# A change to a kernel

A Trainium2 kernel in raw Bass. Each change is traced through the code before it is run; then its result is given, and at the end why.

## The inputs

From the reference program:

~~~python
D_MODEL = 1024
BATCH = 1
SEQ = 1024
DEPTH = 2
CHUNK = 64
N_EVEN = (DEPTH + 1) // 2
N_ODD = DEPTH // 2
A_HEADS = 8
A_KV_HEADS = 2
A_HEAD_DIM = 64
A_WINDOW = 128
A_WIN_CHUNKS = A_WINDOW // CHUNK
ROPE_THETA = 10000.0
B_HEADS = 4
B_HEAD_DIM = 128
B_CONV = 4
NORM_EPS = 1e-6
C_WIDTH = D_MODEL
C_HEADS = 4
C_BLOCK = C_WIDTH // C_HEADS
C_CONV = 4
C_EXP = 8.0
N_GROUPS = 4
EXPERTS_PER_GROUP = 8
N_EXPERTS = N_GROUPS * EXPERTS_PER_GROUP
TOP_K_INNER = 2
D_EXPERT = 512
MOE_BLOCK = 128
DN_ALPHA = (2.0 * DEPTH) ** 0.25
DN_BETA = (8.0 * DEPTH) ** -0.25
LN_EPS = 1e-5
A_Q = A_HEADS * A_HEAD_DIM
A_KV = A_KV_HEADS * A_HEAD_DIM
B_W = B_HEADS * B_HEAD_DIM
HYB_IN = A_Q + 2 * A_KV + 4 * B_W + 2 * B_HEADS
HYB_MIX = A_Q + B_W
HYB_SPLITS = [A_Q, A_Q + A_KV, A_Q + 2 * A_KV, A_Q + 2 * A_KV + 3 * B_W,
              A_Q + 2 * A_KV + 4 * B_W, A_Q + 2 * A_KV + 4 * B_W + B_HEADS]
kernel_name = "hybrid_swa_deltanet_rglru_hmoe"
F32 = jnp.float32
~~~

The reference program's inputs, by name, type and shape:

~~~text
x: float32 [1, 1024, 1024]
positions: int32 [1, 1024]
hyb_w_in: float32 [1, 1024, 2824]
hyb_sinks: float32 [1, 8]
hyb_conv_w: float32 [1, 4, 1536]
hyb_a_log: float32 [1, 4]
hyb_dt_bias: float32 [1, 4]
hyb_norm_g: float32 [1, 128]
hyb_w_out: float32 [1, 1024, 1024]
rec_w_in: float32 [1, 1024, 2048]
rec_conv_w: float32 [1, 4, 1024]
rec_conv_b: float32 [1, 1024]
rec_w_a: float32 [1, 4, 256, 256]
rec_b_a: float32 [1, 1024]
rec_w_x: float32 [1, 4, 256, 256]
rec_b_x: float32 [1, 1024]
rec_lambda: float32 [1, 1024]
rec_w_out: float32 [1, 1024, 1024]
moe_rg_w: float32 [2, 1024, 4]
moe_rg_b: float32 [2, 4]
moe_re_w: float32 [2, 1024, 32]
moe_re_b: float32 [2, 32]
moe_w_gate: float32 [2, 32, 1024, 512]
moe_w_up: float32 [2, 32, 1024, 512]
moe_w_down: float32 [2, 32, 512, 1024]
ln_g: float32 [2, 2, 1024]
ln_b: float32 [2, 2, 1024]
~~~

## The kernel

This version passes the check below. Parts that the changes do not touch are left out, as marked.

~~~python
from contextlib import ExitStack
import numpy as np
import concourse.bass as bass
from concourse import mybir
from concourse.alu_op_type import AluOpType as ALU
ACT = mybir.ActivationFunctionType
F32 = mybir.dt.float32
F32R = mybir.dt.float32r
I32 = mybir.dt.int32
AX = mybir.AxisListType.X
P = 128
SEQ = 1024
D = 1024
NT = SEQ // P
KC = D // P
# ... lines 16 to 32 left out
PIECES = 6
PIECE = 2048
# ... lines 35 to 37 left out
N_QK = 5
# ... lines 39 to 86 left out
def program(nc, a, out, stop=None):
    ctx = ExitStack()
    with ctx:
        def sb(name, shape, dt=F32, scope=ctx):
            return scope.enter_context(nc.sbuf_tensor(name, shape, dt))
        def sb_both(name, shape, scope=ctx):
            with ExitStack() as passing:
                plain = sb(name, shape, scope=passing)
            return plain, sb(name + "_r", shape, F32R, scope=scope)
# ... lines 96 to 105 left out
        ps = ctx.enter_context(nc.psum_tensor("ps", [P, 8, HALF], F32))
        h, h_r = sb_both("h", [P, NT, D])
        hT, hT_r = sb_both("hT", [P, KC, SEQ])
        cst = sb("cst", [P, N_CONST])
        rows = sb("rows", [P, N_ROW])
        gates = sb("gates", [P, 2, NT])
# ... lines 112 to 114 left out
        m = Machine(nc, a, sb, sb_both, sem, ps, h, h_r, hT, hT_r, cst, rows, gates, src_idx, dst_idx, ctl, h_dram, y_dram)
# ... lines 116 to 140 left out
class Machine:
    def __init__(self, nc, a, sb, sb_both, sem, ps, h, h_r, hT, hT_r, cst, rows, gates, src_idx, dst_idx, ctl, h_dram, y_dram):
        self.nc, self.a, self.sb, self.sem = nc, a, sb, sem
        self.sb_both, self.h_r, self.hT_r = sb_both, h_r, hT_r
        self.ps, self.h, self.hT, self.cst, self.rows = ps, h, hT, cst, rows
        self.gates, self.src_idx, self.dst_idx, self.ctl = gates, src_idx, dst_idx, ctl
# ... lines 147 to 160 left out
def hybrid(m):
    nc, a, sb, sem = m.nc, m.a, m.sb, m.sem
    scope = ExitStack()
    with scope:
        z = sb("z", [P, NT, HALF], scope=scope)
        bkq = sb("bkq", [P, 2, B_HEADS, SEQ], scope=scope)
        vb, vb_r = m.sb_both("vb", [P, NT, B_HEADS, P], scope=scope)
# ... lines 168 to 177 left out
def project(m, qT, kT, v_tok, z, bkq, vb, vb_r, beta, g_raw):
    nc, a, sb, sem, ps, hT = m.nc, m.a, m.sb, m.sem, m.ps, m.hT
    scope = ExitStack()
    with scope:
        w_vs, w_vs_r = m.sb_both("w_vs", [P, KC, P + 8], scope=scope)
        w_z = sb("w_z", [P, KC, HALF], scope=scope)
        w_ch, w_lo = m.sb_both("w_ch", [P, 2, KC, P], scope=scope)
# ... lines 185 to 191 left out
        LATER = 9
        w_hi = lambda n: (w_hi_first if n < LATER else w_hi_later)[:, n % 2]
# ... lines 194 to 203 left out
        proj, evac, post, fin = sem("projected"), sem("evacuated"), sem("posted"), sem("finished")
        conv, silu = sem("convolved"), sem("activated")
        s_dve, s_act, rooted = sem("proj_dve"), sem("proj_act"), sem("proj_rooted")
# ... lines 207 to 209 left out
        with nc.Block() as block:
            @block.sync
            def _(sp):
# ... lines 213 to 220 left out
                for n in range(N_CH):
                    if n >= 2:
                        sp.wait_ge(proj, 2 * NT + n - 1)
                    sp.dma_start(w_ch[:, n % 2], a["w_ch"][n]).then_inc(s_w[n % 2], 16)
            @block.tensor
            def _(pe):
                pe.wait_ge(s_wv, 16)
                pe.wait_ge(s_x, 64)
                for g in range(2 * NT):
# ... lines 230 to 233 left out
                    if g >= 4:
                        pe.wait_ge(evac, g - 3)
                    for c in range(KC):
                        mm = pe.matmul(ps[:, g % 4, 0:n], hT[:, c, t * P:(t + 1) * P], w[:, c, :],
                                       start=(c == 0), stop=(c == KC - 1))
                    mm.then_inc(proj, 1)
                def main(n):
                    pe.wait_ge(w_split, n + 1)
                    pe.wait_ge(evac, 2 * NT if n < 2 else 2 * NT + n - 1)
                    for c in range(KC):
                        if n == 0:
                            pe.wait_ge(x_split, c + 1)
                        for u in range(2):
                            cols = slice(u * HALF, (u + 1) * HALF)
                            mm = three(pe, ps[:, 2 * (n % 2) + u, :], (w_hi(n)[:, c, :], w_lo[:, n % 2, c, :]),
                                       (x_hi[c][:, cols], x_lo[:, c, cols]), c == 0, c == KC - 1)
                    mm.then_inc(proj, 1)
                def after(n):
                    if n == 0:
                        pe.wait_ge(s_in, 64)
                    if n < N_QK:
                        pe.wait_ge(evac, 2 * NT + n + 1)
                    else:
                        pe.wait_ge(silu, n - N_QK + 1)
                    if n >= 2:
                        pe.wait_ge(fin, n - 1)
                    b = 4 + 2 * (n % 2)
                    if n < 13:
                        lhs = m.c(C_PERM) if n < N_QK else m.c(C_ONES)
                        for u in range(2):
                            rhs = (raw[:, n % 2, CONV - 1 + u * HALF:CONV - 1 + (u + 1) * HALF] if n < N_QK
                                   else sq[:, n % 2, u * HALF:(u + 1) * HALF])
                            mm = pe.matmul(ps[:, b + u, :], lhs, rhs, start=True, stop=True)
                    else:
                        for t in range(NT):
                            mm = pe.transpose(ps[:, b + t // 4, (t % 4) * P:(t % 4 + 1) * P],
                                              sq[:, n % 2, t * P:(t + 1) * P], m.c(C_ID))
                    mm.then_inc(post, 1)
                for n in range(N_CH):
                    main(n)
                    if n:
                        after(n - 1)
                after(N_CH - 1)
            @block.scalar
            def _(act):
                steps = Steps(act, s_act)
                def take_w(n):
                    act.wait_ge(s_w[n % 2], 16 * (n // 2 + 1))
                    if n >= LATER:
                        act.wait_ge(fin, N_QK)
                    act.activation(w_hi(n), w_ch[:, n % 2], ACT.Copy).then_inc(w_taken, 1)
                act.wait_ge(s_x, 64)
                for c in range(KC - 1):
                    act.activation(x_hi[c], hT[:, c, :], ACT.Copy).then_inc(x_taken, 1)
                for g in range(2 * NT):
                    t = g % NT
                    if g == NT:
                        act.wait_ge(proj, NT)
                        act.activation(x_hi[KC - 1], hT[:, KC - 1, :], ACT.Copy).then_inc(x_taken, 1)
                        take_w(0)
                        take_w(1)
                    act.wait_ge(proj, g + 1)
                    if g < NT:
                        steps.link(act.activation(v_tok[:, t, :], ps[:, g % 4, 0:P], ACT.Copy))
                        act.activation(small[:, t, :], ps[:, g % 4, P:P + 8], ACT.Copy).then_inc(evac, 1)
                    else:
                        act.activation(z[:, t, :], ps[:, g % 4, :], ACT.Silu).then_inc(evac, 1)
                act.wait_ge(ang, 1)
                act.activation(sin, sin, ACT.Sin).then_inc(trig, 1)
                act.activation(cos, cos, ACT.Sin).then_inc(trig, 1)
                act.wait_ge(evac, NT)
                act.activation(beta[:], small[:, :, 0:4], ACT.Sigmoid).then_inc(soft_out, 1)
                act.wait_ge(soft_in, 1)
                act.activation(soft[:, 1, :], soft[:, 1, :], ACT.Exp, scale=-1.0).then_inc(soft_out, 1)
                act.wait_ge(s_in, 64)
                act.activation(soft[:, 5, 0:4], m.rows[:, R_ALOG:R_ALOG + 4], ACT.Exp).then_inc(soft_out, 1)
                act.wait_ge(zero, 1)
                def root(n):
                    act.wait_ge(post, n + 1)
                    act.wait_ge(fin, n)
                    act.activation(tmp.rearrange("p (u f) -> p u f", u=2), ps[:, 4 + 2 * (n % 2):6 + 2 * (n % 2), :],
# ... lines 315 to 324 stand in the diff
                        act.wait_ge(conv, n - N_QK + 1)
                        if n < 13:
                            kq, i = (1, n - N_QK) if n < 9 else (0, n - 9)
                            steps.link(act.activation(bkq[:, kq, i, :], acc, ACT.Silu))
# ... lines 329 to 336 stand in the diff
                steps.link(v.memset(eps[:], NORM_EPS))
                v.memset(raw[:, :, 0:CONV - 1], 0.0).then_inc(zero, 1)
                v.wait_ge(s_in, 64)
                turns, angle = raw[:, 0, CONV - 1:], raw[:, 1, CONV - 1:]
                steps.link(v.tensor_copy(sin, pos))
                steps.link(v.tensor_scalar(angle, sin, m.c(C_INV, 1), None, ALU.mult))
                two_pi = 2.0 * np.pi
                p1 = 6.28125
                p2 = float(np.float32(np.round((two_pi - p1) * 2 ** 20) / 2 ** 20))
                p3 = float(np.float32(two_pi - p1 - p2))
                magic = float(1.5 * 2 ** 23)
                for k, dst in enumerate((sin, cos)):
                    steps.link(v.tensor_scalar(turns, angle, float(np.float32(1.0 / two_pi)), 0.25 * k, ALU.mult, ALU.add))
                    steps.link(v.tensor_scalar(turns, turns, magic, None, ALU.add))
                    steps.link(v.tensor_scalar(turns, turns, magic, None, ALU.subtract))
                    steps.link(v.scalar_tensor_tensor(dst, turns, -p1, angle, ALU.mult, ALU.add))
                    steps.link(v.scalar_tensor_tensor(dst, turns, -p2, dst, ALU.mult, ALU.add))
                    steps.link(v.scalar_tensor_tensor(dst, turns, -p3, dst, ALU.mult, ALU.add))
                    if k:
                        steps.link(v.tensor_scalar(dst, dst, float(np.pi / 2), None, ALU.add))
                    last = v.tensor_scalar(dst, dst, PI, -PI, ALU.min, ALU.max)
                    if k:
                        last.then_inc(ang, 1)
                    else:
                        steps.link(last)
                v.wait_ge(evac, NT)
                x = soft[:, 0, :]
                dt_row = m.rows[:, None, R_DT:R_DT + 4].to_broadcast([P, NT, 4])
                steps.link(v.tensor_tensor(x.rearrange("p (t f) -> p t f", f=4), small[:, :, 4:8], dt_row, ALU.add))
                steps.link(v.tensor_scalar(soft[:, 2, :], x, -1.0, None, ALU.mult))
                v.tensor_tensor(soft[:, 1, :], x, soft[:, 2, :], ALU.max).then_inc(soft_in, 1)
                v.wait_ge(soft_out, 3)
                log1p_steps(v, steps, soft[:, 1, :], soft[:, 1, :], soft[:, 2, :], soft[:, 3, :], soft[:, 4, :])
                steps.link(v.scalar_tensor_tensor(x, x, 0.0, soft[:, 1, :], ALU.max, ALU.add))
                rate = soft[:, 5:6, 0:4].to_broadcast([P, NT, 4])
                steps.link(v.tensor_tensor(g_raw[:], x.rearrange("p (t f) -> p t f", f=4), rate, ALU.mult))
                steps.link(v.tensor_scalar(g_raw[:], g_raw[:], -1.0, None, ALU.mult))
                def split_w(n):
                    v.wait_ge(w_taken, n + 1)
                    take_low(v, w_lo[:, n % 2], w_ch[:, n % 2], w_hi(n)).then_inc(w_split, 1)
                split_w(0)
                split_w(1)
                v.wait_ge(proj, 2 * NT)
                for c in range(KC):
                    v.wait_ge(x_taken, c + 1)
                    take_low(v, x_lo[:, c, :], hT[:, c, :], x_hi[c]).then_inc(x_split, 1)
                v.wait_ge(evac, 2 * NT)
                v.wait_ge(trig, 2)
                def finish_tile(n):
                    v.wait_ge(post, n + 1)
                    both = ps[:, 4 + 2 * (n % 2):6 + 2 * (n % 2), :]
                    halves = lambda x: x.rearrange("p (u f) -> p u f", u=2)
                    if n < N_QK:
                        dst = qT[:, n, :] if n < 4 else kT[:]
                        steps.link(v.tensor_tensor(dst, raw[:, n % 2, CONV - 1:], cos, ALU.mult))
                        steps.link(v.tensor_tensor(halves(tmp), both, halves(sin), ALU.mult))
                        v.tensor_tensor(dst, dst, tmp, ALU.add).then_inc(fin, 1)
                    elif n < 13:
                        kq, i = (1, n - N_QK) if n < 9 else (0, n - 9)
                        v.wait_ge(rooted, n - N_QK + 1)
                        steps.link(v.reciprocal(tmp, tmp))
                        v.scalar_tensor_tensor(bkq[:, kq, i, :], tmp, P ** -0.5 if kq else 1.0, bkq[:, kq, i, :],
                                               ALU.mult, ALU.mult).then_inc(fin, 1)
                    else:
                        i = n - 13
                        v.tensor_tensor(vb[:, :, i, :], both.rearrange("p u (t f) -> p (u t) f", f=P),
                                        beta[:, :, i:i + 1].to_broadcast([P, NT, P]), ALU.mult).then_inc(fin, 1)
                for n in range(N_CH):
                    if n >= N_QK:
                        i = n - N_QK
                        v.wait_ge(evac, 2 * NT + n + 1)
                        if i:
                            v.wait_ge(silu, i)
                        steps.link(v.tensor_scalar(acc, raw[:, n % 2, 0:SEQ], conv_w[:, i, 0:1], None, ALU.mult))
                        for k in range(1, CONV):
                            ins = v.scalar_tensor_tensor(acc, raw[:, n % 2, k:k + SEQ], conv_w[:, i, k:k + 1], acc,
                                                         ALU.mult, ALU.add)
                            if k < CONV - 1:
                                steps.link(ins)
                        ins.then_inc(conv, 1)
# ... lines 417 to 422 left out
    nc, sb, sem, ps, hT = m.nc, m.sb, m.sem, m.ps, m.hT
    scope = ExitStack()
# ... lines 425 to 559 left out
def delta_net(m, z, bkq, vb, beta, g_raw):
    nc, sb, sem, ps, hT = m.nc, m.sb, m.sem, m.ps, m.hT
    scope = ExitStack()
    H, L = B_HEADS, LEVELS
    with scope:
# ... lines 565 to 577 left out
        bank = lambda b: ps[:, b, :].rearrange("p (h w) -> p h w", w=P)
# ... lines 579 to 590 left out
        with nc.Block() as block:
# ... lines 592 to 715 left out
                            if l == 0:
                                v.wait_ge(x_out, lv(t, l))
                                steps.link(v.tensor_tensor(T[:, j], mat(C_ID), X[:, j], ALU.subtract))
                                ins = v.tensor_tensor(TT[:, j], mat(C_ID), bank(4 * j + 2), ALU.subtract)
                            else:
                                if l < L - 1:
                                    steps.link(v.tensor_tensor(T[:, j], T[:, j], bank(4 * j + 1), ALU.subtract))
                                ins = v.tensor_tensor(TT[:, j], TT[:, j], bank(4 * j + 2), ALU.subtract)
                            ins.then_inc(t_out, 1)
                    for t in ts:
                        j = t % 2
                        v.wait_ge(p1_mm, t + 1)
                        v.tensor_tensor(v_new[:, j], u[:, j], bank(4 * j + 1), ALU.subtract).then_inc(v_out, 1)
                        v.wait_ge(o_mm, t + 1)
                        for hd in range(H):
                            ins = v.scalar_tensor_tensor(state[:, hd], state[:, hd], expg[:, j, hd, P - 1:P],
                                                         ps[:, 4 * j + 3, hd * P:(hd + 1) * P], ALU.mult, ALU.add)
                        ins.then_inc(s_out, 1)
                    for t in ts:
                        j = t % 2
                        v.wait_ge(rms_out, t + 1)
                        steps.link(v.reciprocal(ms[:, j], ms[:, j]))
                        steps.link(v.tensor_tensor(o[:, j], bank(4 * j + 2), col(ms[:, j]), ALU.mult))
                        norm_g = m.rows[:, None, R_NORM:R_NORM + P].to_broadcast([P, H, P])
                        steps.link(v.tensor_tensor(o[:, j], o[:, j], norm_g, ALU.mult))
                        v.tensor_tensor(o[:, j], o[:, j], z[:, t, :].rearrange("p (h w) -> p h w", w=P),
                                        ALU.mult).then_inc(y_out, 1)
            @block.scalar
            def _(act):
                steps = Steps(act, s_act)
                act.wait_ge(gc_out, 1)
                act.activation(bg[:], Gc[:], ACT.Exp).then_inc(bg_exp, 1)
                for pair in range(NT // 2):
                    ts = (2 * pair, 2 * pair + 1)
                    for t in ts:
                        j = t % 2
                        act.wait_ge(diff, t + 1)
                        act.activation(expg[:, j], bank(4 * j), ACT.Exp)
                        act.activation(kgs[:, j], kgs[:, j], ACT.Exp)
                        act.activation(decay[:, j], decay[:, j], ACT.Exp).then_inc(expd, 1)
                    for t in ts:
                        j = t % 2
                        act.wait_ge(uw_mm, t + 1)
                        act.activation(u[:, j], bank(4 * j + 3), ACT.Copy)
                        act.activation(wT[:, j], bank(4 * j), ACT.Copy).then_inc(uw_out, 1)
                    for t in ts:
                        j = t % 2
                        act.wait_ge(o_mm, t + 1)
                        for hd in range(H):
                            ins = act.activation(junk[:, j, hd], ps[:, 4 * j + 2, hd * P:(hd + 1) * P], ACT.Square,
                                                 accum_out=ms[:, j, hd:hd + 1])
                        ins.then_inc(squared, 1)
                    for t in ts:
                        j = t % 2
                        act.wait_ge(squared, t + 1)
                        act.activation(ms[:, j], ms[:, j], ACT.Sqrt, scale=1.0 / P, bias=eps[:, 0:1]).then_inc(rms_out, 1)
                    for t in ts:
                        act.wait_ge(y_turned, t + 1)
                        act.activation(hT[:, 4:8, span(t)], bank(4 * (t % 2)), ACT.Copy).then_inc(y_done, 1)
            @block.gpsimd
            def _(pool):
                for pair in range(NT // 2):
                    ts = (2 * pair, 2 * pair + 1)
                    for t in ts:
                        j = t % 2
                        pool.wait_ge(expd, t + 1)
                        pool.tensor_tensor(decay[:, j], decay[:, j], mat(C_UTRI), ALU.mult).then_inc(masked, 1)
                    for l in range(L):
                        for t in ts:
                            j = t % 2
                            pool.wait_ge(at_out, t + 1)
                            if l:
                                pool.wait_ge(x_mm, lv(t, l - 1))
                            pool.tensor_tensor(CT[:, j], AT[:, j], mat(C_LEVEL + l * P), ALU.mult).then_inc(ct_out, 1)
                        if l == 0:
                            for t in ts:
                                j = t % 2
                                pool.tensor_tensor(qg[:, j], bkq[:, 1, :, span(t)], expg[:, j], ALU.mult).then_inc(qg_out, 1)
def recurrent(m):
    nc, a, sb, sem, ps, hT = m.nc, m.a, m.sb, m.sem, m.ps, m.hT
# ... lines 796 to 804 stand in the diff
        rate = sb("rate", [P, 6, KC], scope=scope)
        gate = sb("gelu", [P, KC, SEQ], scope=scope)
        xr = sb("xr", [P, KC, SEQ], scope=scope)
        raw = gate[:, 5:KC, :].rearrange("p c s -> p (c s)")[:, 0:2 * (CONV - 1 + SEQ)].rearrange("p (j s) -> p j s", j=2)
        s_vec, s_ax, s_w = sem("vec_in"), sem("ax_in"), [sem(f"rw_in{j}") for j in range(2)]
        proj, evac, conv, zero = sem("r_proj"), sem("r_evac"), sem("r_conv"), sem("r_zero")
        s_dve, ax_mm, ax_out, decays, scanned = sem("r_dve"), sem("ax_mm"), sem("ax_out"), sem("r_decays"), sem("scanned")
        x_taken, x_split, w_taken, w_split = (sem(x) for x in ("rx_taken", "rx_split", "rw_taken", "rw_split"))
        lam_in, lam_exp, rate_out, rooted, prepared = (sem(x) for x in ("lam_in", "lam_exp", "rate_out", "rooted", "prepared"))
        N = 2 * KC
        with nc.Block() as block:
            @block.sync
            def _(sp):
                sp.dma_start(vec[:], a["rec_vec"]).then_inc(s_vec, 16)
                for n in range(N):
                    if n >= 2:
                        sp.wait_ge(proj, n - 1)
                    sp.dma_start(w_ch[:, n % 2], a["rec_w_ch"][n]).then_inc(s_w[n % 2], 16)
                    if n == 3:
                        sp.dma_start(w_ax[:], a["w_ax"]).then_inc(s_ax, 16)
            @block.tensor
            def _(pe):
                for n in range(N):
                    j = n % 2
                    pe.wait_ge(w_split, n + 1)
                    if n >= 2:
                        pe.wait_ge(evac, n - 1)
                    for c in range(KC):
                        if n == 0:
                            pe.wait_ge(x_split, c + 1)
                        for hf in range(2):
                            cols = slice(hf * HALF, (hf + 1) * HALF)
                            mm = three(pe, ps[:, 2 * j + hf, :], (w_hi[:, j, c, :], w_lo[:, j, c, :]),
                                       (x_hi[:, c, cols], x_lo[:, c, cols]), c == 0, c == KC - 1)
                    mm.then_inc(proj, 1)
                pe.wait_ge(s_ax, 16)
                for c in range(KC):
                    hd, q = c // 2, c % 2
# ... lines 843 to 853 stand in the diff
            def _(act):
                def take_w(n):
                    act.wait_ge(s_w[n % 2], 16 * (n // 2 + 1))
                    act.activation(w_hi[:, n % 2], w_ch[:, n % 2], ACT.Copy).then_inc(w_taken, 1)
                take_w(0)
                for c in range(KC):
                    act.activation(x_hi[:, c, :], hT[:, c, :], ACT.Copy).then_inc(x_taken, 1)
                take_w(1)
                act.wait_ge(lam_in, 1)
                act.activation(rate[:, 1, :], rate[:, 1, :], ACT.Exp, scale=-1.0).then_inc(lam_exp, 1)
                act.wait_ge(zero, 1)
                for n in range(N):
                    act.wait_ge(proj, n + 1)
                    src = ps[:, 2 * (n % 2):2 * (n % 2) + 2, :]
                    if n < KC:
                        if n >= 2:
                            act.wait_ge(conv, n - 1)
                        act.activation(raw[:, n % 2, CONV - 1:].rearrange("p (u f) -> p u f", u=2), src,
                                       ACT.Copy).then_inc(evac, 1)
                    else:
                        if n == KC + 5:
                            act.wait_ge(conv, KC)
                        act.activation(gate[:, n - KC, :].rearrange("p (u f) -> p u f", u=2), src,
                                       ACT.Gelu_apprx_tanh).then_inc(evac, 1)
# ... lines 878 to 898 stand in the diff
                v.memset(raw[:, :, 0:CONV - 1], 0.0).then_inc(zero, 1)
                def split_w(n):
                    v.wait_ge(w_taken, n + 1)
                    take_low(v, w_lo[:, n % 2], w_ch[:, n % 2], w_hi[:, n % 2]).then_inc(w_split, 1)
                split_w(0)
                for c in range(KC):
                    v.wait_ge(x_taken, c + 1)
                    take_low(v, x_lo[:, c, :], hT[:, c, :], x_hi[:, c, :]).then_inc(x_split, 1)
                split_w(1)
                v.wait_ge(s_vec, 16)
                lam = vec[:, 7, :]
                steps.link(v.tensor_scalar(rate[:, 0, :], lam, -1.0, None, ALU.mult))
                v.tensor_tensor(rate[:, 1, :], lam, rate[:, 0, :], ALU.max).then_inc(lam_in, 1)
                v.wait_ge(lam_exp, 1)
                log1p_steps(v, steps, rate[:, 1, :], rate[:, 1, :], rate[:, 2, :], rate[:, 3, :], rate[:, 4, :])
                steps.link(v.scalar_tensor_tensor(rate[:, 0, :], rate[:, 0, :], 0.0, rate[:, 1, :], ALU.max, ALU.add))
                steps.link(v.tensor_scalar(rate[:, 0, :], rate[:, 0, :], 8.0, None, ALU.mult))
                v.tensor_scalar(rate[:, 5, :], rate[:, 0, :], -1.0, None, ALU.mult).then_inc(rate_out, 1)
                for n in range(KC):
                    v.wait_ge(evac, n + 1)
                    dst = xr[:, n, :]
                    steps.link(v.tensor_scalar(dst, raw[:, n % 2, 0:SEQ], vec[:, 0, n:n + 1], vec[:, 4, n:n + 1],
                                               ALU.mult, ALU.add))
                    for k in range(1, CONV):
                        ins = v.scalar_tensor_tensor(dst, raw[:, n % 2, k:k + SEQ], vec[:, k, n:n + 1], dst,
                                                     ALU.mult, ALU.add)
                        if k < CONV - 1:
                            steps.link(ins)
                    ins.then_inc(conv, 1)
                    split_w(n + 2)
                for n in range(KC, N - 2):
                    split_w(n + 2)
                v.wait_ge(conv, KC)
# ... lines 932 to 944 stand in the diff
                        v.tensor_tensor(hT[:, c, :], gate[:, c, :], hc, ALU.mult).then_inc(scanned, 1)
def three(pe, out, lhs, rhs, start, stop):
    pe.matmul(out, lhs[0], rhs[0], start=start, stop=False)
    pe.matmul(out, lhs[0], rhs[1], start=False, stop=False)
    return pe.matmul(out, lhs[1], rhs[0], start=False, stop=stop)
def take_low(v, low, whole, high):
    return v.tensor_tensor(low, whole, high.bitcast(F32), ALU.subtract)
class LayerNorm:
    def __init__(self, m, name, scope, g_row, b_row):
        self.h, self.g_row, self.b_row = m.h, g_row, b_row
        self.stats = m.sb(f"{name}_stats", [P, 2, 17], scope=scope)
        self.eps = m.sb(f"{name}_eps", [P, 1], scope=scope)
        self.varied, self.rooted, self.scaled, self.normed, self.gained, self.ready = (
            m.sem(f"{name}_{x}") for x in ("varied", "rooted", "scaled", "normed", "gained", "ready"))
    def statistics(self, v, steps, t):
        x, st = self.h[:, t, :], self.stats[:, t % 2]
        v.bn_stats(st[:, 0:6], x[:, 0:HALF])
        steps.link(v.bn_stats(st[:, 6:12], x[:, HALF:]))
        v.bn_aggr(st[:, 12:14], st[:, 0:12]).then_inc(self.varied, 1)
    def root(self, act, t):
        st = self.stats[:, t % 2]
        act.wait_ge(self.varied, t + 1)
        act.activation(st[:, 14:15], st[:, 13:14], ACT.Sqrt, bias=self.eps[:, 0:1]).then_inc(self.rooted, 1)
    def scale(self, v, steps, t):
        st = self.stats[:, t % 2]
        v.wait_ge(self.rooted, t + 1)
        steps.link(v.reciprocal(st[:, 15:16], st[:, 14:15]))
        v.scalar_tensor_tensor(st[:, 16:17], st[:, 12:13], -1.0, st[:, 15:16], ALU.mult, ALU.mult).then_inc(self.scaled, 1)
    def normalise(self, act, t):
        x, st = self.h[:, t, :], self.stats[:, t % 2]
        act.wait_ge(self.scaled, t + 1)
        act.activation(x, x, ACT.Identity, scale=st[:, 15:16], bias=st[:, 16:17]).then_inc(self.normed, 1)
    def gain(self, v, t):
        v.wait_ge(self.normed, t + 1)
        v.tensor_tensor(self.h[:, t, :], self.h[:, t, :], self.g_row, ALU.mult).then_inc(self.gained, 1)
    def shift(self, pool, t):
        pool.wait_ge(self.gained, t + 1)
        pool.tensor_tensor(self.h[:, t, :], self.h[:, t, :], self.b_row, ALU.add).then_inc(self.ready, 1)
def out_projection(m, layer, raw, landed):
    nc, a, sb, sem, ps, h, hT = m.nc, m.a, m.sb, m.sem, m.ps, m.h, m.hT
    scope = ExitStack()
    n_ = lambda x: f"{x}_o{layer}"
    with scope:
        w_out, w_lo = m.sb_both(n_("w_out"), [P, KC, D], scope=scope)
        w_hi = sb(n_("w_out_hi"), [P, KC, D], F32R, scope=scope)
        y_hi = sb(n_("y_hi"), [P, KC, SEQ], F32R, scope=scope)
        y_lo = m.hT_r
        ln = sb(n_("ln"), [P, 2, D], scope=scope)
        norm = LayerNorm(m, n_("norm"), scope, ln[:, 0, :], ln[:, 1, :])
        ready = norm.ready
        w_route = sb(n_("w_route"), [P, KC, ROUTES], scope=scope)
        s_wr = sem(n_("w_route_in"))
        s_w = [sem(n_(f"w_in{q}")) for q in range(4)]
        s_ln, proj, summed, turned, out, stored, s_dve = (sem(n_(x)) for x in
            ("ln_in", "proj", "summed", "turned", "ht_out", "h_stored", "dve"))
        y_taken, y_split, w_taken, w_split = (sem(n_(x)) for x in ("y_taken", "y_split", "w_taken", "w_split"))
        order = [("y", 0), ("y", 1), ("w", 0), ("w", 1), ("y", 2), ("w", 2), ("w", 3), ("y", 3),
                 ("w", 4), ("w", 5), ("y", 4), ("w", 6), ("w", 7), ("y", 5), ("y", 6), ("y", 7)]
        with nc.Block() as block:
            @block.gpsimd
            def _(pool):
                pool.wait_ge(s_ln, 16)
                for t in range(NT):
                    norm.shift(pool, t)
            @block.sync
            def _(sp):
                for q in range(4):
                    sp.dma_start(w_out[:, 2 * q:2 * q + 2, :], a["w_out"][layer][:, 2 * q:2 * q + 2, :]).then_inc(s_w[q], 16)
                sp.dma_start(ln[:], a["ln"][layer, 0].partition_broadcast(P)).then_inc(s_ln, 16)
                sp.dma_start(w_route[:], a["w_route"][layer]).then_inc(s_wr, 16)
                for k in range(RING - 1):
                    load_piece(sp, m, layer, 0, k, raw[:, k, :], landed[k])
                for t in range(NT):
                    sp.wait_ge(ready, t + 1)
                    sp.dma_start(m.h_dram[t * P:(t + 1) * P, :], h[:, t, :]).then_inc(stored, 16)
                sp.wait_ge(stored, 16 * NT)
            @block.tensor
            def _(pe):
                def turn(t):
                    pe.wait_ge(ready, t + 1)
# ... lines 1025 to 1034 left out
                for t in range(NT):
# ... lines 1036 to 1039 left out
                    for c in range(KC):
                        if t == 0:
                            pe.wait_ge(w_split, c + 1)
                        for hf in range(2):
                            cols = slice(hf * HALF, (hf + 1) * HALF)
                            mm = three(pe, ps[:, 2 * (t % 2) + hf, :], (y_hi[:, c, rows], y_lo[:, c, rows]),
                                       (w_hi[:, c, cols], w_lo[:, c, cols]), c == 0, c == KC - 1)
# ... lines 1047 to 1057 left out
            def _(v):
                steps = Steps(v, s_dve)
                steps.link(v.memset(norm.eps[:], LN_EPS))
                for kind, n in order:
# ... lines 1062 to 1065 left out
                    else:
                        v.wait_ge(w_taken, n + 1)
                        take_low(v, w_lo[:, n, :], w_out[:, n, :], w_hi[:, n, :]).then_inc(w_split, 1)
                v.wait_ge(s_ln, 16)
                for t in range(NT):
# ... lines 1071 to 1076 left out
                    norm.scale(v, steps, t)
                    norm.gain(v, t)
            @block.scalar
            def _(act):
                for kind, n in order:
# ... lines 1082 to 1084 left out
                    else:
                        act.wait_ge(s_w[n // 2], 16)
                        act.activation(w_hi[:, n, :], w_out[:, n, :], ACT.Copy).then_inc(w_taken, 1)
                for t in range(NT + 1):
                    if t < NT:
                        norm.root(act, t)
# ... lines 1091 to 1095 left out
def load_piece(sp, m, layer, e, k, dst, landed):
# ... lines 1097 to 1103 left out
    sp.dma_start(dst.rearrange("p (c f) -> p c f", c=steps), src[:, at:at + steps, :]).then_inc(landed, 16)
def router(m, layer):
    nc, a, sb, sem, ps, hT, cst = m.nc, m.a, m.sb, m.sem, m.ps, m.hT, m.cst
    scope = ExitStack()
    n_ = lambda x: f"{x}_r{layer}"
    with scope:
# ... lines 1110 to 1113 left out
        both = sb(n_("both"), [P, NT, EXPERTS], scope=scope)
# ... lines 1115 to 1126 left out
        with nc.Block() as block:
# ... lines 1128 to 1146 left out
            def _(v):
# ... lines 1148 to 1181 left out
                link(v.reciprocal(m.gates[:, 0, :], k[:, 2, :]))
                link(v.tensor_tensor(m.gates[:, 1, :], m.gates[:, 0, :], k[:, 5, :], ALU.mult))
# ... lines 1184 to 1242 left out
def expert_blocks(m, layer, raw, landed):
    nc, a, sb, sem, ps, cst, hT = m.nc, m.a, m.sb, m.sem, m.ps, m.cst, m.hT
    scope = ExitStack()
    n_ = lambda x: f"{x}_e{layer}"
    with scope:
        w_hi = sb(n_("w_hi"), [P, PIECES, PIECE], F32R, scope=scope)
# ... lines 1249 to 1272 left out
        with nc.Block() as block:
# ... lines 1274 to 1319 left out
            def _(pe):
# ... lines 1321 to 1325 left out
                def weights(piece, cols):
                    return w_hi[:, piece, cols], w_lo[:, piece, cols]
# ... lines 1328 to 1372 left out
            def _(act):
                def take(q, j, k):
# ... lines 1375 to 1378 left out
                    act.activation(w_hi[:, k, :], ring[nth % RING], ACT.Copy).then_inc(taken, 1)
# ... lines 1380 to 1406 left out
            def _(v):
                def rest(q, j, k):
                    v.wait_ge(taken, PIECES * (2 * q + j) + k + 1)
                    v.tensor_tensor(w_lo[:, k, :], ring[(PIECES * j + k) % RING], w_hi[:, k, :].bitcast(F32), ALU.subtract
# ... lines 1411 to 1435 left out
def combine(m, layer, out):
    nc, a, sb, sem, ps, h, hT = m.nc, m.a, m.sb, m.sem, m.ps, m.h, m.hT
    scope = ExitStack()
    n_ = lambda x: f"{x}_c{layer}"
    with scope:
# ... lines 1441 to 1447 left out
        with nc.Block() as block:
# ... lines 1449 to 1470 left out
            def _(v):
# ... lines 1472 to 1474 left out
                for t in range(NT + 1):
                    if t < NT:
# ... lines 1477 to 1479 left out
                        steps.link(v.scalar_tensor_tensor(x, y[:, t % 4, 0, :], m.gates[:, 0, t:t + 1], x, ALU.mult, ALU.add))
                        v.scalar_tensor_tensor(x, y[:, t % 4, 1, :], m.gates[:, 1, t:t + 1], x, ALU.mult, ALU.add
# ... lines 1482 to 1486 left out
                    if t < NT:
                        norm.scale(v, steps, t)
# ... lines 1489 to 1498 left out
            def _(act):
                for t in range(NT):
                    act.activation(h[:, t, :], h[:, t, :], ACT.Copy, scale=ALPHA).then_inc(weighted, 1)
                for t in range(NT + 1):
                    if t < NT:
                        norm.root(act, t)
# ... lines 1505 to 1510 left out
def lay_out(x, positions, hyb_w_in, hyb_sinks, hyb_conv_w, hyb_a_log, hyb_dt_bias, hyb_norm_g,
# ... lines 1512 to 1523 left out
    out = {
# ... lines 1525 to 1530 left out
        "w_ch": tiles(ch),
# ... lines 1532 to 1537 left out
        "w_ax": np.stack([rec_w_a[0], rec_w_x[0]]).reshape(2, 4, 2, P, 2 * P).transpose(3, 0, 1, 2, 4),
# ... lines 1539 to 1555 left out
~~~

## The check

Each version is built for the chip and then run in the instruction-level simulator with its race detector on. The run must end, and the outputs must be finite and agree with the reference within bounds. A version can fail by a data race, a semaphore race, a deadlock, NaN or inf, wrong values, a read of memory that it has not written, or a refusal by the build. The simulator fills memory that was never written with NaN and refuses most reads of bytes that still belong to an earlier tile. The race detector takes semaphore waits and drains, with what follows from them, as order. Queue order serves between TensorE's matmuls and transposes, except in the row-tile case below; on another engine it does not order a compute instruction's write after an earlier compute instruction's read, whatever the distance. It also counts as data races, when nothing orders them, two engines on one PSUM bank and 32-partition quadrant, reads included; two matmuls from different row tiles of one tiling mode into one bank and quadrant; and two Pool instructions in which different Q7 cores both read or both write the same 16 partitions, the cores being counted from each operand's start partition. A wait on an engine's compute instruction covers its earlier compute instructions. Most reads of SBUF or PSUM bytes last written under another tensor's name are refused, padding included.

## Change 1, to the kernel above

~~~diff
--- before.py
+++ after.py
@@ -315,10 +315,14 @@
                                    ACT.Sqrt, bias=eps[:, 0:1]).then_inc(rooted, 1)
                 for n in range(N_CH):
                     act.wait_ge(proj, 2 * NT + n + 1)
-                    if n >= 2:
+                    if n >= N_QK + 2:
+                        act.wait_ge(conv, n - 1 - N_QK)
+                    elif n >= 2:
                         act.wait_ge(fin, n - 1)
                     act.activation(raw[:, n % 2, CONV - 1:].rearrange("p (u f) -> p u f", u=2),
                                    ps[:, 2 * (n % 2):2 * (n % 2) + 2, :], ACT.Copy).then_inc(evac, 1)
+                    if N_QK <= n - 1 < 13:
+                        root(n - 1)
                     if n + 2 < N_CH:
                         take_w(n + 2)
                     if n >= N_QK:
@@ -329,8 +333,6 @@
                             act.activation(sq[:, n % 2, :], bkq[:, kq, i, :], ACT.Square).then_inc(silu, 1)
                         else:
                             act.activation(sq[:, n % 2, :], acc, ACT.Silu).then_inc(silu, 1)
-                    if N_QK <= n - 1 < 13:
-                        root(n - 1)
             @block.vector
             def _(v):
                 steps = Steps(v, s_dve)
@@ -796,9 +798,10 @@
     scope = ExitStack()
     with scope:
         w_ch, w_lo = m.sb_both("rw_ch", [P, 2, KC, P], scope=scope)
-        w_hi = sb("rw_hi", [P, 2, KC, P], F32R, scope=scope)
+        w_hi_place, w_hi = m.sb_both("rw_hi", [P, 2, KC, P], scope=scope)
         gates, x_hi = m.sb_both("rx_hi", [P, KC, SEQ], scope=scope)
-        r, i, root = gates[:, 0:2, :], gates[:, 2:4, :], gates[:, 4:6, :]
+        r, i = gates[:, 0:4, :], gates[:, 4:8, :]
+        root = [w[:, k].rearrange("p c w -> p (c w)") for w in (w_ch, w_hi_place) for k in range(2)]
         x_lo = m.hT_r
         w_ax = sb("w_ax", [P, 2, 4, 2, 2 * P], scope=scope)
         vec = sb("rec_vec", [P, 8, KC], scope=scope)
@@ -843,11 +846,11 @@
                     pe.wait_ge(conv, KC)
                     for x in range(2):
                         k = 2 * c + x
-                        if k >= 2:
-                            pe.wait_ge(ax_out, k - 1)
+                        if k >= 4:
+                            pe.wait_ge(ax_out, k - 3)
                         for hf in range(2):
                             for kt in range(2):
-                                mm = pe.matmul(ps[:, 4 + 2 * x + hf, :], w_ax[:, x, hd, kt, q * P:(q + 1) * P],
+                                mm = pe.matmul(ps[:, 4 * q + 2 * x + hf, :], w_ax[:, x, hd, kt, q * P:(q + 1) * P],
                                                xr[:, 2 * hd + kt, hf * HALF:(hf + 1) * HALF], start=(kt == 0), stop=(kt == 1))
                         mm.then_inc(ax_mm, 1)
             @block.scalar
@@ -878,21 +881,25 @@
                     if n + 2 < N:
                         take_w(n + 2)
                 act.wait_ge(rate_out, 1)
-                for c in range(KC):
-                    j = c % 2
+                def decays_of(c):
+                    j, b = c % 4, 4 * (c % 2)
                     for x, dst in enumerate((r, i)):
                         act.wait_ge(ax_mm, 2 * c + x + 1)
-                        if c >= 2:
-                            act.wait_ge(scanned, c - 1)
-                        act.activation(dst[:, j, :].rearrange("p (u f) -> p u f", u=2), ps[:, 4 + 2 * x:6 + 2 * x, :],
+                        if c >= 4:
+                            act.wait_ge(scanned, c - 3)
+                        act.activation(dst[:, j, :].rearrange("p (u f) -> p u f", u=2), ps[:, b + 2 * x:b + 2 * x + 2, :],
                                        ACT.Sigmoid, bias=vec[:, 5 + x, c:c + 1]).then_inc(ax_out, 1)
                     act.wait_ge(ax_out, 2 * c + 2)
-                    act.activation(root[:, j, :], r[:, j, :], ACT.Tanh, scale=rate[:, 0, c:c + 1])
+                    act.activation(root[j], r[:, j, :], ACT.Tanh, scale=rate[:, 0, c:c + 1])
                     act.activation(r[:, j, :], r[:, j, :], ACT.Exp, scale=rate[:, 5, c:c + 1]).then_inc(decays, 1)
-                    if c % 2:
-                        for d in (c - 1, c):
-                            act.wait_ge(prepared, d + 1)
-                            act.activation(root[:, d % 2, :], root[:, d % 2, :], ACT.Sqrt).then_inc(rooted, 1)
+                for c in range(2):
+                    decays_of(c)
+                for c0 in range(0, KC, 2):
+                    for c in range(c0 + 2, min(c0 + 4, KC)):
+                        decays_of(c)
+                    for d in (c0, c0 + 1):
+                        act.wait_ge(prepared, d + 1)
+                        act.activation(root[d % 4], root[d % 4], ACT.Sqrt).then_inc(rooted, 1)
             @block.vector
             def _(v):
                 steps = Steps(v, s_dve)
@@ -932,13 +939,13 @@
                 for c0 in range(0, KC, 2):
                     v.wait_ge(decays, c0 + 2)
                     for c in (c0, c0 + 1):
-                        s, den, j = root[:, c % 2, :], xr[:, c, :], c % 2
+                        s, den, j = root[c % 4], xr[:, c, :], c % 4
                         steps.link(v.tensor_tensor(i[:, j, :], i[:, j, :], xr[:, c, :], ALU.mult))
                         steps.link(v.tensor_scalar(den, s, 1.0, None, ALU.add))
                         steps.link(v.reciprocal(den, den))
                         v.scalar_tensor_tensor(s, s, 2.0, den, ALU.mult, ALU.mult).then_inc(prepared, 1)
                     for c in (c0, c0 + 1):
-                        s, hc, j = root[:, c % 2, :], xr[:, c, :], c % 2
+                        s, hc, j = root[c % 4], xr[:, c, :], c % 4
                         v.wait_ge(rooted, c + 1)
                         steps.link(v.tensor_tensor(i[:, j, :], i[:, j, :], s, ALU.mult))
                         steps.link(v.tensor_tensor_scan(hc, r[:, j, :], i[:, j, :], 0.0, ALU.mult, ALU.add))
~~~

### Trace

**Step 1. Hunks in order.**
- Hunk 1 (`project`, ACT): for n >= 7 the write of `raw[:, n % 2]` waits on `conv` instead of `fin`. `root(n - 1)` moves ahead of `take_w(n + 2)` and ahead of the silu of chunk n.
- Hunk 2: the old place of `root(n - 1)` is removed.
- Hunk 3 (`recurrent`): `w_hi` comes from `sb_both`. `r` and `i` grow to four slots each of `gates`. `root` becomes four [P, 1024] views, two in `w_ch` and two in `w_hi_place`.
- Hunk 4 (PE): the gate matmuls go to banks `4 * q + 2 * x + hf` instead of `4 + 2 * x + hf`. The reuse wait becomes `ax_out >= k - 3`, for k >= 4.
- Hunk 5 (ACT): `decays_of(c)` uses slot c % 4 and bank base 4 * (c % 2), and runs two chunks ahead of the `Sqrt`.
- Hunk 6 (DVE): slots become c % 4.

**Step 2. `raw` under the new wait.** At n = 7, ACT writes `raw[:, 1]`, whose last reader is the convolution of n = 5. The wait is `conv >= 7 - 1 - 5 = 1`, and that convolution makes the first increment. At n = 8 it is `conv >= 2`, the convolution of n = 6. At n = 16 it is 10, for n = 14. For n = 5 and 6 the branch `elif n >= 2` keeps `fin >= 4` and `fin >= 5`, which cover the rotary readers of n = 3 and 4. The counts match in each case.

**Step 3. What else did the lost `fin` wait protect?** For n = 6..13, `root(n - 1)` still waits on `post >= n` and `fin >= n - 1`, now before the silu. For n = 14..16 there is no `root`. Is `sq[:, n % 2]` free there? At n = 15 its reader is PE's `after(13)`. PE issues `main(14)`, `after(13)`, `main(15)`, and ACT has waited for `proj >= 2 * NT + 16`, the increment of `main(15)`. A wait on an engine's compute instruction covers its earlier compute instructions, so `after(13)` is done. At n = 14 and 16 the same wait covers `after(12)` and `after(14)`. `acc` is guarded by `conv` on one side and `silu` on the other.

**Step 4. Can the moved `root` deadlock?** Take n = 6. `root(5)` needs `post >= 6`, from `after(5)`, issued after `main(6)`. `after(5)` needs `silu >= 1`, made in ACT's trip 5, and `fin >= 4`. `main(6)` needs the split of weights 6, taken in trip 4. `root(5)` also needs `fin >= 5`, the finish of tile 4. None of these needs `take_w(8)` or the silu of 6. The tail of the DVE loop is left out. With a finish that lags by one chunk, neither order of finish and `split_w(n + 2)` makes a cycle. At n = 13, `root(12)` needs `silu >= 8`, from trip 12, which precedes it.

**Step 5. New storage in `recurrent`.** `w_hi_place` and `w_hi` are made by the same helper as `w_ch` and `w_lo`. `w[:, k]` is [P, 8, 128], flattened to [P, 1024], the shape of `r[:, j, :]`. The first write of `root[0]` is the `Tanh`, under the plain name, and the reads by DVE and by `Sqrt` come after it. The earlier readers of those bytes are PE's matmuls. ACT has waited for `proj >= 16` in its last trip of `for n in range(N)`, so all sixteen chunks are done. DVE's splits are covered through `w_split`, which PE waited on. `gates` slots 6 and 7 cover `x_hi` bytes, whose readers are closed by the same `proj >= 16`. Little space is added; only views change.

**Step 6. PSUM banks of the gate matmuls.** The main loop writes `ps[:, 2 * j + hf, :]`: chunk 14 fills banks 0 and 1, chunk 15 fills banks 2 and 3. ACT empties them with `src = ps[:, 2 * (n % 2):2 * (n % 2) + 2, :]`, each after `proj >= n + 1`, and increments `evac`.
The gate matmuls used to stay in banks 4 to 7. Now c = 0 has q = 0: x = 0 writes banks 0 and 1, x = 1 writes banks 2 and 3. Is there a wait for `evac` 15 and 16 before them?
- Inside the main loop the last wait is `pe.wait_ge(evac, n - 1)` at n = 15, so `evac >= 14`. That covers chunk 13 only.
- `pe.wait_ge(s_ax, 16)` concerns a DMA started when the weight loader reached n = 3.
- `pe.wait_ge(conv, KC)` needs `conv >= 8`. DVE makes the eighth increment after `evac >= 8` and before `split_w(9)`. It implies nothing about `evac` 15 or 16.
- For k = 0..3 the wait `if k >= 4` does not run.

**Step 7. Following the order by hand.** PE completes `main(15)` and makes `proj` 16. Next in its queue are four matmuls into banks 0 and 1, then four into banks 2 and 3, with nothing left to wait for. ACT can begin its `Gelu_apprx_tanh` of chunk 15, which reads banks 2 and 3, only after `proj >= 16`. The PE write to these banks has no wait on that read. For banks 0 and 1, ACT's read of chunk 14 follows `proj >= 15`. Nothing ties it to the matmul of c = 0 either, though `main(15)` may take long enough for it to end. The Trainium skill's PSUM page says that a TensorE write and a ScalarE read of one bank and quadrant at once is a collision and that the hardware does not arbitrate. Here the `start=True` write can also replace chunk 15's result before it is read.

**Step 8. Does another path close it?** ACT waits for `ax_mm` after its loop, which orders its later reads behind PE and not PE behind ACT's earlier reads. The `ax_out` waits begin at k = 4: `ax_out >= 1` there does imply the `evac` reads, but eight matmuls into banks 0 and 1 and into banks 2 and 3 for c = 0, plus those of c = 1, precede it. The suspicion stands.

**Step 9. Remaining places.** Bank reuse from k = 4: it writes banks 0 and 1, last read for k = 0, and `ax_out >= 1` matches. k = 15 reuses k = 11 with `ax_out >= 12`. Slot reuse at c = 4 needs `scanned >= 1`, and c = 7 needs 4. ACT does `decays_of` 0 to 3, then `Sqrt` of 0 and 1. DVE scans 0 and 1, after which `decays_of(4)` and `(5)` pass, so no cycle forms. DVE overwrites `xr[:, c0]` after `decays >= c0 + 2`, when both chunks' matmuls have completed.

**Step 10. Weighing.** The `project` change and the slot rotation hold. The one fault is certain on every schedule as a missing order: PE's first gate matmuls in banks 0 to 3 against ACT's last two evacuations. Wrong values could follow from it, but the race detector should report the unordered accesses first. The forecast is a data race in PSUM.

Verdict before the run: it fails with a data race (chance of passing: 4 in 100).

### Result

The version failed with a data race.

~~~text
PsumBankConflict: PSUM bank conflict (core 0): PE WRITE(ps) and the earlier Activation READ(ps) both use PSUM bank 0, partitions 0-31, and nothing orders them: the earlier instruction is Activation instruction #751 and engine PE is only synchronized with Activation instructions through #750.
Prior Instruction I-8143 : ACT Activation wait:S[r_proj]>=15 out=[dt.float32@gelu_set+6144:[[8192, 128], [1, 1024]]] in=[dt.float32@ps_set:[[4096, 128], [1, 1024]], 0, 1, 0] func=ActivationFunctionType.Gelu_apprx_tanh  update:S[r_evac]++1
Current Instruction I-7979 :  PE Matmult wait:S[r_conv]>=8 out=[dt.float32@ps_set:[[4096, 128], [1, 512]]] in=[dt.float32@xr_set:[[8192, 128], [1, 512]], dt.float32@w_ax_set:[[4096, 128], [1, 128]]] start_tensor_calc=True stop_tensor_calc=False tile_size=(128, 128) tile_position=(0, 0) 
~~~

## Trying a fix

Steps 6 and 7 found it. I-8143, waiting for `r_proj` >= 15, is chunk 14's Gelu read of bank 0; PE's k = 0 matmul waits only for `r_conv` >= 8. PE is synchronized through #750, the read is #751. A repair must supply `evac >= N`, which covers banks 2 and 3 too.

~~~diff
--- before.py
+++ after.py
@@ -842,4 +842,5 @@
                     mm.then_inc(proj, 1)
                 pe.wait_ge(s_ax, 16)
+                pe.wait_ge(evac, N)
                 for c in range(KC):
                     hd, q = c // 2, c % 2
~~~

N is 16 and ACT increments `evac` once per chunk, so the wait orders every gate matmul after the last two evacuations. These need only `proj`, `conv` and the weight takes already in flight, never `ax_mm`, so no cycle forms. Later reuse is covered by `ax_out`. The remaining risk is wrong values from the `project` reordering, which ran before the first report, or a second fault in the four-slot views, which the first report could have hidden; recounting their waits shows none. Chance of passing: 88 in 100.

The patched version passed the check.

The pass confirms the added order before the gate matmuls. It cures the fault in this check; the patched version was not run on a chip. Banks 0 and 1 needed only `evac` 15, so k = 0 waits for one count more than it must. The matmuls of k = 1 write banks 2 and 3 and need `evac` 16 in any case, and the later ones stand behind them in the queue. No run tested the `project` hunks or the four slots alone. The printed code shows no other place to mend.

## Why change 1 failed

The rule comes from the check and the PSUM page: a TensorE write and a ScalarE read of one bank and quadrant need an order. Before the change the gates used banks 4 to 7, which the main loop never touches, so no `evac` wait was needed. On a chip, PSUM does not arbitrate: an overlap raises a collision error with wrong reads, and an early `start=True` write would replace chunk results. Chunk 15 is the more exposed; not run.

The trace in hindsight. Steps 6 and 7 decided it and hold. Step 7 treats chunk 15 as the main exposure but also names the chunk 14 read of banks 0 and 1, which is the pair in the message; step 8 rightly finds that the `ax_out` wait at k = 4 comes too late.

Step 4 leaned on the unprinted end of the DVE loop in `project`. The patched version keeps that reordering, the new `raw` wait, the `root` views and the four slots, so its pass settles the doubts of steps 2 to 5 and 9 for this check, though for all of them together and not one by one. The trace named no second fault, and none appeared.

To carry over. When matmuls move to PSUM banks that an earlier loop used, compare the evacuation count that TensorE has waited for, directly or through other semaphores, with the count of the last evacuation of each of those banks, and check that the first trips, which skip the new reuse wait, are covered.
